# A change to a kernel

A Trainium2 kernel in Tile. Each change is traced through the code before it is run; then its result is given, and at the end why.

## The inputs

From the reference program:

~~~python
D_MODEL = 1024
BATCH = 1
SEQ = 256
DEPTH = 2
GRID_W = 64
CTX_LEN = 256
N_FOURIER_GROUPS = 4
FOURIER_GROUP = 128
FOURIER_WIDTH = N_FOURIER_GROUPS * FOURIER_GROUP
N_Q_HEADS = 8
N_KV_HEADS = 2
HEAD_DIM = 64
GROUP = N_Q_HEADS // N_KV_HEADS
ATTN_WIDTH = N_Q_HEADS * HEAD_DIM
KV_WIDTH = N_KV_HEADS * HEAD_DIM
WINDOW = 128
BLOCK = 128
ROPE_BASE = 10000.0
OFF_Q = FOURIER_WIDTH
OFF_K = OFF_Q + ATTN_WIDTH
OFF_V = OFF_K + KV_WIDTH
OFF_G = OFF_V + KV_WIDTH
IN_WIDTH = OFF_G + 2 * D_MODEL
D_FF_DENSE = 2816
N_EXPERTS = 8
TOP_K = 2
D_FF_EXPERT = 3584
N_DENSE = (DEPTH + 1) // 2
N_MOE = DEPTH // 2
N_MOD = 6
EPS = 1e-6
NEG = -1e30
kernel_name = "hybrid_fourier_swa_moe_dit"
_drawn_inputs = setup_inputs
def setup_inputs(seed: int = 0) -> dict:
    key = jax.random.key(seed)
    ks = jax.random.split(key, 21)
    f32 = jnp.float32
    nrm = lambda k, shp, s: jax.random.normal(k, shp, f32) * s
    D = D_MODEL
    return {
        "x": nrm(ks[0], (BATCH, SEQ, D), 1.0),
        "c": nrm(ks[1], (BATCH, D), 1.0),
        "ctx": nrm(ks[2], (BATCH, CTX_LEN, D), 1.0),
        "c_ctx": nrm(ks[3], (D,), 1.0),
        "w_mod": nrm(ks[4], (DEPTH, D, N_MOD * D), 0.5 * D ** -0.5),
        "b_mod": nrm(ks[5], (DEPTH, N_MOD * D), 0.02),
        "norm1_g": 1.0 + nrm(ks[6], (DEPTH, D), 0.02),
        "norm2_g": 1.0 + nrm(ks[7], (DEPTH, D), 0.02),
        "w_in": nrm(ks[8], (DEPTH, D, IN_WIDTH), D ** -0.5),
        "sink": nrm(ks[9], (DEPTH, N_Q_HEADS), 0.5),
        "w_fourier": nrm(ks[10], (DEPTH, FOURIER_WIDTH, D), FOURIER_WIDTH ** -0.5),
        "w_attn": nrm(ks[11], (DEPTH, ATTN_WIDTH, D), ATTN_WIDTH ** -0.5),
        "w_out": nrm(ks[12], (DEPTH, D, D), D ** -0.5),
        "w_gate_d": nrm(ks[13], (N_DENSE, D, D_FF_DENSE), D ** -0.5),
        "w_up_d": nrm(ks[14], (N_DENSE, D, D_FF_DENSE), D ** -0.5),
        "w_down_d": nrm(ks[15], (N_DENSE, D_FF_DENSE, D), D_FF_DENSE ** -0.5),
        "w_router": nrm(ks[16], (N_MOE, D, N_EXPERTS), D ** -0.5),
        "w_gate_e": nrm(ks[17], (N_MOE, N_EXPERTS, D, D_FF_EXPERT), D ** -0.5),
        "w_up_e": nrm(ks[18], (N_MOE, N_EXPERTS, D, D_FF_EXPERT), D ** -0.5),
        "w_down_e": nrm(ks[19], (N_MOE, N_EXPERTS, D_FF_EXPERT, D), D_FF_EXPERT ** -0.5),
        "final_g": 1.0 + nrm(ks[20], (D,), 0.02),
    }
def setup_inputs(seed=0):
    import zlib
    import numpy as np
    out = dict(_drawn_inputs(seed))
    spreads = {}
    factors = {'ctx': 2.942, 'norm1_g': 5.73, 'norm2_g': 4.626, 'sink': 8.0, 'final_g': 2.944}
    for name, (base, spread) in spreads.items():
        noise = np.random.default_rng([zlib.crc32(name.encode()), seed]).standard_normal(out[name].shape)
        drawn = base * np.exp(spread * noise) if base else spread * noise
        out[name] = __import__('jax').numpy.asarray(drawn.astype(out[name].dtype))
    for name, factor in factors.items():
        out[name] = (out[name] * factor).astype(out[name].dtype)
    return out
~~~

## The kernel

This version passes the check below. Parts that the changes do not touch are left out, as marked.

~~~python
# ... lines 1 to 5 stand in the diff
from concourse import mybir
from concourse._compat import with_exitstack
from concourse.masks import make_identity
F32 = mybir.dt.float32
F32R = mybir.dt.float32r
I32 = mybir.dt.int32
AF = mybir.ActivationFunctionType
OP = mybir.AluOpType
AX = mybir.AxisListType
PSUM = bass.MemoryType.PSUM
D = 1024
KC = D // 128
TL = 256
TC = 256
T2 = TL + TC
GRID_W = 64
# ... lines 22 to 25 left out
OFF_Q = 512
OFF_K = 1024
OFF_V = 1152
OFF_G = 1280
IN_W = 3328
FF_D = 2816
NE = 8
# ... lines 33 to 35 left out
NEG = -1e30
ROPE_BASE = 10000.0
def shape_tables():
    f = np.float32
    p = np.arange(128)
    tok = np.arange(TL)
    dd = p % HD
    inv = (f(ROPE_BASE) ** (-(np.arange(16, dtype=f)) / f(16))).astype(f)
    pos = np.where((dd // 32 == 0)[:, None], (tok // GRID_W)[None, :], (tok % GRID_W)[None, :]).astype(f)
    ang = (pos * inv[dd % 16][:, None]).astype(f).astype(np.float64)
# ... lines 46 to 48 left out
    ct = 2 * np.pi * ((np.arange(TL)[:, None] * np.arange(TL)[None, :]) % TL) / TL
    norm = 1.0 / np.sqrt(TL * 128.0)
    ctab = (np.cos(ct) * norm).reshape(2, 128, TL).transpose(1, 0, 2).reshape(128, 512)
    stab = (-np.sin(ct) * norm).reshape(2, 128, TL).transpose(1, 0, 2).reshape(128, 512)
    return np.concatenate(
        [ck, sk, np.cos(cc), np.sin(cc), ctab, stab], axis=1).astype(f)
PACE = ({"attn": 0.75, "mod": 0.3}, {"attn": 0.36, "mod": 0.65})
# ... lines 56 to 61 stand in the diff
def hybrid_kernel(ctx, tc, x, c, ctx_in, c_ctx, w_mod, b_mod, norm1_g, norm2_g, w_in, sink, w_fourier,
                  w_attn, w_out, w_gate_d, w_up_d, w_down_d, w_router, w_gate_e, w_up_e, w_down_e,
                  final_g, tabs, out, dbg=None):
    nc = tc.nc
    V, A, P_, G, S = nc.vector, nc.scalar, nc.tensor, nc.gpsimd, nc.sync
    dbg = dbg or {}
    def dump(name, ap):
        if name in dbg:
            S.dma_start(dbg[name], ap)
    const = ctx.enter_context(tc.tile_pool(name="const", bufs=1))
    rawp = ctx.enter_context(tc.tile_pool(name="raw", bufs=2))
    rA = ctx.enter_context(tc.tile_pool(name="rA", bufs=4))
    hlp = ctx.enter_context(tc.tile_pool(name="hl", bufs=3))
    ctx.enter_context(tc.manual_schedule())
    A_st = ExitStack()
# ... lines 77 to 81 left out
    def step(q):
        while bgq[q]:
            try:
                next(bgq[q][0])
                return True
            except StopIteration:
                bgq[q].pop(0)
# ... lines 89 to 100 left out
    def need(l, unit):
        while done.get((l, unit)) is None and step("mod"):
            pass
    class Stream:
        def __init__(self, units, hlp, look, raw_ahead):
            self.units, self.hlp, self.look = units, hlp, look
            self.slots = itertools.repeat((rawp, "raw"))
            self.raw, self.limb = {}, {}
# ... lines 109 to 117 left out
        def load(self):
            if self.loaded == len(self.units):
                return
            n, parts = self.units[self.loaded]
            pool, tag = next(self.slots)
            t = pool.tile([128, 8, 256], F32, name="raw", tag=tag)
            k0 = 0
            for ap, nk in parts:
                S.dma_start(t[:, k0:k0 + nk, :], ap)
                k0 += nk
            self.raw[self.loaded] = t
            self.loaded += 1
# ... lines 130 to 137 left out
                self.highs = self.hlp.tile([128, 2, 8, 128], F32R, name="wh", tag="wh", bufs=3)
# ... lines 139 to 142 left out
        def low(self):
# ... lines 144 to 148 left out
                self.lows = self.hlp.tile([128, 2, 8, 128], F32R, name="wl", tag="wl", bufs=2)
            lo = self.lows[:, k]
# ... lines 151 to 160 left out
        def take(self):
            while self.split_n <= self.next:
                self.split()
            if self.split_n == self.next + 1:
                self.low()
            r = self.limb.pop(self.next)
            self.next += 1
            return r
    def wcols(w, off_rows, n, c0, width):
        return ap_of(w, off_rows * width + c0, [[width, 128], [128 * width, n], [1, 256]])
    def mm3(stream, ps, wh, wl, ks, acts, start=True, stop=True):
        n = len(ks)
        for i, k in enumerate(ks):
            ah, al = acts[i]
# ... lines 175 to 185 left out
    ones = const.tile([128, 128], F32, name="ones")
# ... lines 187 to 207 left out
    def adaln_units(ps_pool, todo, raw_at, nraw, acc_at, nacc, queue, rows=None, may=None):
        total, first, nv0 = sum(t[2] for t in todo), todo[0], todo[0][2]
# ... lines 210 to 250 left out
        def load(i):
            l, u, nv = todo[i // 8]
            r = raw_at(i)
            queue.dma_start(r, ap_of(w_mod, l * D * NMOD * D + (i % 8) * NMOD * D + u * 512,
                                 [[KC * NMOD * D, 128], [1, 512]]))
            return r
# ... lines 257 to 291 left out
    def make_rstd(src, t0, nt):
        sl = slice(t0, t0 + nt)
# ... lines 294 to 302 left out
        ps = ps_pool.tile([128, 2], F32, name="pst", tag="t", bufs=NT_)
# ... lines 304 to 307 left out
    class Norm:
# ... lines 309 to 321 left out
        def a(self, ch, v):
            if ch >= KC:
                return
            sl = slice(v * 256, (v + 1) * 256)
# ... lines 326 to 335 left out
        def chunk(self, ch, v):
# ... lines 337 to 340 left out
            sl = slice(v * 256, (v + 1) * 256)
# ... lines 342 to 349 left out
    def two(n, nk, acts):
        w = [stream.take(), stream.take()]
        ps = [psA.tile([128, 512], F32, name="psp", tag="mm", bufs=3) for _ in range(2)]
        for k in range(nk):
            ah, al = acts(k)
# ... lines 355 to 363 left out
    def tail(nk, acts, done_with, hooks):
        w = [stream.take() for _ in range(3)]
        ps = [psA.tile([128, 512], F32, name="psp", tag="mm", bufs=3) for _ in range(3)]
        n = 0
        for v in range(2):
            sl = slice(v * 256, (v + 1) * 256)
            for i, (wh, wl) in enumerate(w):
                for k in range(nk):
                    ah, al = acts(k)
# ... lines 373 to 381 left out
    def pair(stream, psA, hh, hl, norm=None, hooks={}):
        w = [stream.take(), stream.take()]
        ps = [psA.tile([128, 512], F32, name="psp", tag="mm", bufs=3) for _ in range(2)]
        for v in range(2) if norm else (None,):
            sl = slice(v * 256, (v + 1) * 256) if norm else slice(0, T2)
# ... lines 387 to 400 left out
    def attention(l, nt, sb, ps_pool, QS, QS_at, KK, VV, o_out, prog, xp):
# ... lines 402 to 407 left out
        def scores(i):
# ... lines 409 to 417 left out
            if t < 2:
                o = (1 - t) * 128
                P_.matmul(ps[:, o:o + 128], ident_r, masks[:, t, :], start=False, stop=False,
                          skip_group_check=True)
# ... lines 422 to 443 left out
        def flip(i):
# ... lines 445 to 449 left out
            hi, lo = PT[j, t]
# ... lines 451 to 457 left out
        def values(j, t):
            k0, k1 = keys(t)
            nk = (k1 - k0) // 128
            hi, lo = PT.pop((j, t))
# ... lines 462 to 517 left out
    def fourier_second(abs_, g, ps_pool, f_out):
        for s, ab in enumerate(abs_):
# ... lines 520 to 524 left out
            sl = slice(s * 256, (s + 1) * 256)
            A.activation(f_out[:, 0, g, sl], ps, AF.Copy)
            V.tensor_tensor(f_out[:, 1, g, sl], ps, f_out[:, 0, g, sl].bitcast(F32), op=OP.subtract)
    def mixer_units(l):
        base = l * D * IN_W
# ... lines 530 to 533 left out
        us = [win(OFF_K)] + [win(c0) for c0 in ((0, OFF_Q) if l else (OFF_Q, 0))] + [win(256)]
# ... lines 535 to 545 left out
    def dense_units():
        us = []
# ... lines 548 to 568 left out
        def __init__(self, nm, pool=rA, tag="half", n=T2):
# ... lines 570 to 576 left out
    psA = psA_st.enter_context(tc.tile_pool(name="psA", bufs=2, space=PSUM))
    with ExitStack() as st:
        ld = st.enter_context(tc.tile_pool(name="ld", bufs=1))
# ... lines 580 to 597 left out
        def limbs(c, i, eng):
            h = ld.tile([128, 4, 256], F32R, name="mh", tag="mh", bufs=4)
            lo = ld.tile([128, 4, 256], F32R, name="ml", tag="ml", bufs=4)
# ... lines 601 to 681 left out
        def take():
            early_w.append(stream.take())
            early.append(psA.tile([128, 512], F32, name="psp", tag="mm", bufs=3) if len(early) < 3 else
                         psA.tile([128, 512], F32, name="psq", tag="s", bufs=2))
        def prods(tiles, chunks):
            for i in tiles:
                wh, wl = early_w[i]
# ... lines 689 to 700 left out
        def make_masks():
# ... lines 702 to 704 left out
            G.affine_select(out=mk[:, 0, :], in_=mk[:, 0, :], pattern=[[-1, 128]], base=0,
                            channel_multiplier=1, compare_op=OP.is_ge, fill=NEG)
            G.affine_select(out=mk[:, 1, :], in_=mk[:, 1, :], pattern=[[1, 128]], base=0,
                            channel_multiplier=-1, compare_op=OP.is_ge, fill=NEG)
# ... lines 709 to 776 left out
    def mixer(l, limbs, r16, psk, psv, when_mixed=None, when_merging=None, pre=(), xp=None, room=None):
# ... lines 778 to 780 left out
        def proj(nn):
            wh, wl = stream.take()
# ... lines 783 to 787 left out
        at = attn_st.enter_context(tc.tile_pool(name=f"attn{l}", bufs=1))
        KK = [[at.tile([128, T2], F32R, name=f"kk{kv}{i}") for i in range(2)] for kv in range(NKV)]
        VV = at.tile([128, 4, NKV, 128], F32R, name="VV")
        QS = {}
        def rotate(dst, ps, nn, scale):
            raw = at.tile([128, 256], F32, name="rraw", tag="rr", bufs=2)
# ... lines 794 to 827 left out
        for kv in range(NKV):
            hi, lo = KK[kv]
# ... lines 830 to 850 left out
        def first(g):
# ... lines 852 to 873 left out
        def gate(pool, tag, bufs, t=None):
# ... lines 875 to 879 left out
        def halves(src):
            for k in range(2):
                wh, wl = stream.take()
# ... lines 883 to 936 left out
    def residual(f, ps, v):
        sl = slice(v * 256, (v + 1) * 256)
        V.scalar_tensor_tensor(xT[:, f, sl], ps[:, sl], ga[:, f, v:v + 1], xT[:, f, sl], op0=OP.mult, op1=OP.add)
    def products(n, nk, acts, ssum, q, first_f, last_f, square=True, after=None):
        def done_with(f, ps):
            for v in range(n // 256):
                residual(f, ps, v)
            if square:
                sum_squares(f, ssum, q(n), 0, n)
            if after:
                after(f)
        f = first_f
        if f == 0:
            for f, ps in enumerate(two(n, nk, acts)):
                done_with(f, ps)
            f = 2
        for f in range(f, last_f):
            wh, wl = stream.take()
            ps = psA.tile([128, 512], F32, name="psp", tag="mm", bufs=3)
            mm3(stream, ps[:, :n], wh, wl, range(nk), [acts(k) for k in range(nk)])
            done_with(f, ps)
# ... lines 958 to 971 left out
    with ExitStack() as st:
        r16 = st.enter_context(tc.tile_pool(name="r16", bufs=2))
# ... lines 974 to 997 left out
        first = tail_and_pair(8, y_at, ssum, sq, A2, mod[0][:, 24:32, :], ring, dg, hh, hl)
# ... lines 999 to 1012 left out
        for a, b in PARTS:
            ah = r16.tile([128, 8, T2], F32R, name="ah", tag="ro")
            al = r16.tile([128, 8, T2], F32R, name="al", tag="ro")
            for j in range(a, b, 2):
                sg = []
                for br in range(2):
                    for k in range(2):
                        if j == 0 and br == 0:
                            ps = first[k]
                        else:
                            wh, wl = stream.take()
# ... lines 1024 to 1026 left out
                            t = ff.tile([128, 512], F32, name="sg", tag="sg", bufs=3)
# ... lines 1028 to 1039 left out
            last = b == 22
# ... lines 1041 to 1045 left out
        ring = [wide(ff, "sg", 3) for _ in range(3)] + [wide(ff, "af", 2)]
        dg = ff.tile([128, 4, 128], F32, name="dg", tag="af", bufs=2)
        psk, psv = tail_and_pair(b - a, a_at, ssum, sq, A1, mod[1][:, 0:8, :], ring, dg, hh, hl)
        dump("x2", xT)
    rawx = ctx.enter_context(tc.tile_pool(name="rawx", bufs=2, side="right"))
    stream.slots = itertools.cycle([(rawx, "rawx")] * 2 + [(rawp, "raw")] * 2)
    stream.load()
    stream.load()
    class Whole:
        def __init__(self, pool, tag, **kw):
            self.t = pool.tile([128, 2048], F32, name="raw", tag=tag, **kw)
        def load(self, ap):
            S.dma_start(self.t.rearrange("p (k n) -> p k n", k=ap.shape[1]), ap)
        def parts(self, n):
            w = 2048 // n
            return [self.t[:, i * w:i * w + w] for i in range(n)]
    class Pair:
        def __init__(self, pool, tags):
            self.t = [pool.tile([128, 1024], F32, name="raw", tag=tag) for tag in tags]
        def load(self, ap):
            k = ap.shape[1] // 2
            for i in range(2):
                S.dma_start(self.t[i].rearrange("p (k n) -> p k n", k=k), ap[:, i * k:i * k + k, :])
        def parts(self, n):
            return self.t
    class Four:
        def __init__(self, tiles):
            self.t = tiles
        def load(self, ap):
            k, m = ap.shape[1], 4 // ap.shape[1]
            for i in range(4):
                S.dma_start(self.t[i].rearrange("p a b -> p (a b)"),
                            ap[:, i // m, (i % m) * 512:(i % m) * 512 + 512])
        def parts(self, n):
            return [t.rearrange("p a b -> p (a b)") for t in self.t]
    class Rows:
        def __init__(self, t):
            self.t = t
        def load(self, ap):
            k = ap.shape[1]
            for i in range(k):
                S.dma_start(self.t[:, i * 8 // k:(i + 1) * 8 // k, :],
                            ap[:, i, :].rearrange("p (h n) -> p h n", n=256))
        def parts(self, n):
            return [self.t[:, i * 8 // n:(i + 1) * 8 // n, :] for i in range(n)]
    def single(pool, tag, **kw):
        return lambda: Whole(pool, tag, **kw)
    BL = ((0, 1024), (1024, 1024), (2048, 1024), (3072, 512))
    NB = len(BL)
    BLOCKS = [(e, b) for e in range(NE) for b in range(NB)]
    def expert_units():
# ... lines 1097 to 1102 stand in the diff
                nk = 2048 // wd
                for w in (w_gate_e, w_up_e):
                    for q in range(KC // nk):
                        us.append(ap_of(w, (e * D + q * nk * 128) * FF_E + f0,
                                        [[FF_E, 128], [128 * FF_E, nk], [1, wd]]))
            if j > 0:
                e, b = BLOCKS[j - 1]
                f0, wd = BL[b]
                for q in range(wd // 256):
# ... lines 1112 to 1118 stand in the diff
        return slot
    class Flow:
        def __init__(self, slots):
            self.us, self.free = units_of_experts, list(slots)
# ... lines 1123 to 1128 stand in the diff
                i, slot = self.n_load, self.free.pop(0)
                if i >= last_unit.get(slot, len(self.us)):
                    continue
                self.raw[i] = slot()
                self.slot[i] = slot
                self.raw[i].load(self.us[i])
                self.n_load += 1
        def add(self, slot):
            self.free.append(slot)
            self.load()
        def high(self):
            if not self.todo:
                i = self.n_high
                if i == len(self.us):
                    return
                self.hi[i] = hlp.tile([128, 2048], F32R, name="eh", tag="wh", bufs=3)
                src = self.raw[i].parts(4 if i == len(self.us) - 1 else 2 if i < 2 else 1)
# ... lines 1146 to 1155 stand in the diff
        def low(self):
            if not self.owed:
                return
# ... lines 1159 to 1171 stand in the diff
                if self.n_low < lows and self.owed:
                    self.low()
                else:
                    self.high()
        def take(self, look=2):
            i = self.next
# ... lines 1178 to 1184 stand in the diff
    before = rawx.tile([128, NE, NE], F32, name="before", bufs=1)
    G.affine_select(out=before, in_=ones[:, 0:64].rearrange("p (a b) -> p a b", a=NE),
                    pattern=[[1, NE], [-1, NE]], base=0, channel_multiplier=0, compare_op=OP.is_gt, fill=0.0)
    rt1 = lambda shape, nm: rawx.tile(shape, F32, name=nm, bufs=1)
    w_scaled = rt1([128, KC, NE], "w_scaled")
    w_sum, lgb, lg = rt1([128, NE], "w_sum"), rt1([128, NE], "lgb"), rt1([128, 2, NE], "lg")
    cmp, eq = (rt1([128, 2, NE, NE], nm) for nm in ("cmp", "eq"))
    w_shift = cmp[:, 0]
    d0, dl0 = (rawx.tile([128, 2, 128], F32R, name=nm, bufs=1) for nm in ("d0", "dl0"))
    xl = xT[:, :, 256:512].rearrange("p c (t i) -> p c t i", t=2)
# ... lines 1195 to 1203 stand in the diff
            V.tensor_scalar(d[:, t, :], slot, at[:, t, e:e + 1], on[:, t, e:e + 1],
                            op0=OP.is_equal, op1=OP.mult)
    late_weights = []
    def gather(es, base, info):
        d, dl, w = d0, dl0, 128 * len(es)
        if es[0] > 1 or base:
            d, dl = (ex.tile([128, 2, 256], F32R, name=nm, tag=tag, bufs=1) for nm, tag in
                     (("d", "ych"), ("dl", "ycl")))
        if es[0] or base:
            for i, e in enumerate(es):
                one_hot(d[:, :, i * 128:i * 128 + 128], e)
                if not base:
                    one_hot(dl[:, :, i * 128:i * 128 + 128], e, True)
        yield
        for e in es:
            if e % 3 == 2:
                x3 = raw3.tile([128, 2, KC, 128], F32R, name="x3", tag="raw3")
                info[e].update(x=[x3[:, 0], x3[:, 1]])
            else:
                info[e].update(x=[xp.tile([128, KC, 128], F32R, name=nm, tag=nm) for nm in ("xh", "xlo")])
        nk = 512 // w
        of = ([(th, d)] + ([] if base else [(tl, dl)]), [(tl, d)])
        for ch in range(0, KC, nk):
            for l in range(2):
# ... lines 1228 to 1233 left out
                for i, e in enumerate(es):
                    A.activation(info[e]["x"][l][:, ch:ch + nk, :], p[:, :, i * 128:i * 128 + 128], AF.Copy)
                yield
        if base:
            dl = d
        else:
            V.tensor_tensor(dl[:, :, :w], dl[:, :, :w].bitcast(F32), d[:, :, :w].bitcast(F32), op=OP.add)
        if late_weights:
            for _ in range(6):
                yield
            yield from late_weights.pop()()
            for _ in range(3):
                yield
        for i, e in enumerate(es):
# ... lines 1248 to 1251 left out
            for t in range(2):
                P_.matmul(p[:, 256:257], di[:, t, :], comb[:, t, e:e + 1], start=(t == 0), stop=(t == 1))
            dT = ex.tile([128, 256], F32R, name="dT", tag="dT", bufs=3)
            cs = mp.tile([128, 1], F32, name="cs", tag="cs", bufs=3)
            A.activation(dT, p[:, 0:256], AF.Copy)
            A.activation(cs, p[:, 256:257], AF.Copy)
            info[e].update(dT=dT, cs=cs)
            yield
    with ExitStack() as st:
        r16 = ctx.enter_context(tc.tile_pool(name="r8", bufs=2, side="right"))
        srow, hrow = [], []
        def rows_of_norm(lp):
            scale_cols(A2, 1, 4, g2col(1), 1)
            V.tensor_tensor(w_scaled, wr, A2[:, :, 0:1].to_broadcast([128, KC, NE]), op=OP.mult)
            V.tensor_tensor(w_shift, wr, mod[1][:, 24:32, 0:1].to_broadcast([128, KC, NE]), op=OP.mult)
            V.tensor_reduce(w_sum, w_shift.rearrange("p k e -> p e k"), AX.X, OP.add)
# ... lines 1268 to 1272 left out
            pb = psA.tile([128, NE], F32, name="pb", tag="t", bufs=NT_)
            P_.matmul(pb, ones, w_sum, start=True, stop=True)
# ... lines 1275 to 1283 left out
        def diagonals(col, q, lp, tag):
            dg = lp.tile([128, 4, 128], F32, name="dg", tag=tag, bufs=1)
            V.tensor_tensor(dg, ident[:, None, :].to_broadcast([128, 4, 128]),
                            col[:, 4 * q:4 * q + 4].to_broadcast([128, 4, 128]), op=OP.mult)
            return dg
        def row(dst, dg):
            p = psA.tile([128, 4, 128], F32, name="prow", tag="t", bufs=NT_)
            P_.matmul(p, ones, dg, start=True, stop=True)
            A.activation(dst, p, AF.Copy)
        xp = ctx.enter_context(tc.tile_pool(name="xp", bufs=2, side="right"))
# ... lines 1294 to 1296 left out
        drain("mod")
        mp = ctx.enter_context(tc.tile_pool(name="mp", bufs=1, side="right"))
        raw3 = ctx.enter_context(tc.tile_pool(name="raw3", bufs=1, side="right"))
        slots_of = [single(raw3, "raw3")] + [single(rA, "half")] * 4 + [single(r16, "ro"), single(raw2, "raw2")]
        slots_of += [single(rawp, "raw")] * 2 + [single(rawx, "rawx")] * 2
        last_unit[slots_of[0]] = unit_at[NB + 2]
# ... lines 1303 to 1315 stand in the diff
        pl = [psA.tile([128, NE], F32, name="pl", tag="s", bufs=2) for _ in range(2)]
        px = {}
        def logits(f):
            for t in range(2):
                P_.matmul(pl[t], xT[:, f, t * 128:(t + 1) * 128], w_scaled[:, f, :],
                          start=(f == 0), stop=(f == KC - 1))
# ... lines 1322 to 1326 left out
        def scaled(q, t):
            V.tensor_tensor(xa[t][q], px[t], srow[q], op=OP.mult)
            A.activation(xl[:, 4 * q:4 * q + 4, t, :], px[t], AF.Copy)
        dgs = []
        slot = cols
        G.iota(slot, pattern=[[1, 128]], base=0, channel_multiplier=0, allow_small_or_imprecise_dtypes=True)
# ... lines 1333 to 1341 left out
        ssum = mg.tile([128, TL], F32, name="ssum", tag="y1", bufs=1)
        products(TL, 8, lambda k: (yh[:, k, :], yl[:, k, :]), ssum,
                 lambda n: mg.tile([128, n], F32, name="sq", tag="sq", bufs=2), 0, 8, after=after)
        flow.add(until(unit_at[2], lambda: Pair(xp, ("xh", "xlo"))))
        flow.high()
# ... lines 1347 to 1354 left out
        for t in range(2):
            V.scalar_tensor_tensor(lg[:, t, :], pl[t], rstd[:, t:t + 1], lgb, op0=OP.mult, op1=OP.add)
        me = lg[:, :, :, None].to_broadcast([128, 2, NE, NE])
        ot = lg[:, :, None, :].to_broadcast([128, 2, NE, NE])
        V.tensor_tensor(cmp, ot, me, op=OP.is_gt)
        V.tensor_tensor(eq, ot, me, op=OP.is_equal)
        V.tensor_tensor(eq, eq, before[:, None].to_broadcast([128, 2, NE, NE]), op=OP.mult)
        V.tensor_tensor(cmp, cmp, eq, op=OP.add)
        V.tensor_reduce(rank, cmp, AX.X, OP.add)
        V.tensor_scalar(sel, rank, 1.5, None, op0=OP.is_lt)
        pp = psA.tile([128, 3, NE], F32, name="pp", tag="t", bufs=NT_)
        P_.matmul(pp[:, 0, :], upto, sel[:, 0, :], start=True, stop=True)
        P_.matmul(pp[:, 1, :], ones, sel[:, 0, :], start=True, stop=False)
        P_.matmul(pp[:, 1, :], upto, sel[:, 1, :], start=False, stop=True)
        P_.matmul(pp[:, 2, :], ones, sel[:, 0, :], start=True, stop=False)
        P_.matmul(pp[:, 2, :], ones, sel[:, 1, :], start=False, stop=True)
        scaled(1, 1)
        flow.add(until(unit_at[NB], lambda: Rows(xT[:, :, 0:256])))
        def normed(q):
            for t in range(2):
                x_ = xa[t][q].rearrange("p k i -> p (k i)")
                V.scalar_tensor_tensor(x_, x_, rstd[:, t:t + 1], hrow[q].rearrange("p k i -> p (k i)"),
                                       op0=OP.mult, op1=OP.add)
                A.activation(th[:, t, q * 512:(q + 1) * 512], x_, AF.Copy)
        def low_limbs(q):
            for t in range(2):
# ... lines 1381 to 1400 stand in the diff
        flow.low()
        flow.high()
        next(g0)
# ... lines 1404 to 1409 stand in the diff
        dump("x3", xT)
    A_st.close()
    with ExitStack() as st:
        ex = st.enter_context(tc.tile_pool(name="ex", bufs=2))
        ga2b = xT[:, :, 0:128]
        fgb = xT[:, :, 128:256]
        slots_of += [single(r16, "ro")]
        flow.free += slots_of[-1:]
        flow.free.append(until(unit_at[NB], lambda: Four(
            [ex.tile([128, 4, 128], F32, name="raw", tag=tag, bufs=n)
             for tag, n in (("yt", 2), ("yt", 2), ("ych", 1), ("ycl", 1))])))
        flow.load()
        def weights():
            mx = mp.tile([128, 2], F32, name="mx")
            V.tensor_reduce(mx, lg, AX.X, OP.max)
            V.tensor_tensor(lg, lg, mx[:, :, None].to_broadcast([128, 2, NE]), op=OP.subtract)
            yield
            A.activation(comb, lg, AF.Exp)
            yield
            V.tensor_tensor(comb, comb, sel, op=OP.mult)
            V.tensor_reduce(mx, comb, AX.X, OP.add)
            V.reciprocal(mx, mx)
            V.tensor_tensor(comb, comb, mx[:, :, None].to_broadcast([128, 2, NE]), op=OP.mult)
        def rows_of_gates():
            dg = []
            for q in range(2):
                dg.append(ex.tile([128, 4, 128], F32, name="dgx", tag="yt"))
                V.tensor_tensor(dg[q], ident[:, None, :].to_broadcast([128, 4, 128]),
                                ga[:, 4 * q:4 * q + 4, 0:1].to_broadcast([128, 4, 128]), op=OP.mult)
            yield
            for q in range(2):
                p = psB.tile([128, 4, 128], F32, name="pgb", tag="t")
                P_.matmul(p, ones, dg[q], start=True, stop=True)
                A.activation(ga2b[:, 4 * q:4 * q + 4, :], p, AF.Copy)
                yield
        def row_of_final_gain():
            rows = []
            for q in range(2):
                r = ex.tile([128, 4, 128], F32, name="fgr", tag="yt")
# ... lines 1449 to 1452 left out
            for q in range(2):
                p = psB.tile([128, 4, 128], F32, name="pfg", tag="t", bufs=2)
                P_.matmul(p.rearrange("p k i -> p (k i)"), ones[0:1, :], rows[q], start=True, stop=True)
                A.activation(fgb[:, 4 * q:4 * q + 4, :], p, AF.Copy)
                yield
        def scatter(py, info):
            yt = []
            for q in range(2):
                yt.append(ex.tile([128, 4, 128], F32, name="yt", tag="yt"))
# ... lines 1462 to 1464 left out
            for q in range(2):
                yh = ex.tile([128, 4, 128], F32R, name="ych", tag="ych", bufs=1)
                yl = ex.tile([128, 4, 128], F32R, name="ycl", tag="ycl", bufs=1)
                A.activation(yh, yt[q], AF.Copy)
                yield
                V.tensor_tensor(yl, yt[q], yh.bitcast(F32), op=OP.subtract)
                yield
                for t in range(2):
                    p = psB.tile([128, 4, 128], F32, name="psc", tag="t", bufs=2)
                    P_.matmul(p, info["dT"][:, t * 128:(t + 1) * 128], yh, start=True, stop=False)
                    P_.matmul(p, info["dT"][:, t * 128:(t + 1) * 128], yl, start=False, stop=True)
                    V.tensor_tensor(xl[:, 4 * q:4 * q + 4, t, :], xl[:, 4 * q:4 * q + 4, t, :], p, op=OP.add)
                    yield
        last = {}
        def scale_last(q, py, info):
            yt = last[q] = ex.tile([128, 4, 128], F32, name="ytl", tag="yt")
            V.scalar_tensor_tensor(yt, py[q].rearrange("p (k i) -> p k i", k=4), info["cs"],
                                   ga2b[:, 4 * q:4 * q + 4, :], op0=OP.mult, op1=OP.mult)
        def finish(info):
            xg = {}
            def to_tokens(t, q):
                xs = xl[:, 4 * q:4 * q + 4, t, :]
                p = psB.tile([128, 4, 128], F32, name="psc", tag="t", bufs=2)
                P_.matmul(p, info["dT"][:, t * 128:(t + 1) * 128].bitcast(F32), last[q], start=True, stop=True)
                V.tensor_tensor(xs, xs, p, op=OP.add)
                sq = ex.tile([128, 4, 128], F32, name="sq", tag="sg", bufs=1)
                A.activation(sq, xs, AF.Square, accum_out=ssq[:, q, t:t + 1])
            def norm(t):
                V.tensor_tensor(ss4[:, t:t + 1], ssq[:, 0, t:t + 1], ssq[:, 1, t:t + 1], op=OP.add)
                make_rstd(ss4[:, t:t + 1], t, 1)
            def gain(t):
                xg[t] = ex.tile([128, 4, 128], F32, name="xg", tag=("eah", "sg")[t], bufs=1)
                V.tensor_tensor(xg[t], xl[:, 0:4, t, :], fgb[:, 0:4, :], op=OP.mult)
            def write(t):
                fo = ex.tile([128, 4, 128], F32, name="fo", tag=("eal", "yt")[t], bufs=1 + t)
                V.scalar_tensor_tensor(fo, xl[:, 4:8, t, :], rstd[:, t:t + 1], fgb[:, 4:8, :],
                                       op0=OP.mult, op1=OP.mult)
                A.activation(xg[t], xg[t], AF.Copy, scale=rstd[:, t:t + 1])
# ... lines 1503 to 1510 left out
            gain(0)
            gain(1)
            norm(1)
            write(0)
            write(1)
        def experts(base, flow):
# ... lines 1517 to 1524 stand in the diff
                for _ in range(3):
                    next(g)
            act, aT, py = {}, {}, {}
            end = len(BLOCKS)
            due, point = [], [0]
            def at(n, f):
                due.append((point[0] + n, f))
            def pass_point():
                point[0] += 1
                for x in [x for x in due if x[0] <= point[0]]:
# ... lines 1535 to 1543 stand in the diff
                        P_.matmul(ps, x[:, k, :], w[:, c:c + 512], start=(start and ps_id[i] not in seen),
# ... lines 1545 to 1557 stand in the diff
                eb = []
                def copy():
# ... lines 1560 to 1568 stand in the diff
            for j in range(end + 1):
                if j < end:
                    e, b = BLOCKS[j]
                    wd = BL[b][1]
                    nk = 2048 // wd
                    if j == NB and base == 0:
                        bgq["attn"].append(rows_of_gates())
                    if j == 2:
                        bgq["attn"].append(gather([1], base, info))
                    if j == 17 and base == 0:
# ... lines 1579 to 1589 stand in the diff
                    sg = []
                    for br, ps in enumerate((pg, pu)):
                        nu = KC // nk
                        for q in range(nu):
                            unit(e, [(ps[:, h:h + 512], q * nk + k, k * wd + h)
                                     for k in range(nk) for h in range(0, wd, 512)],
                                 xh, xlo, q == 0, q == nu - 1, 0 if j == 0 and br == 0 and q == 0 else 2)
                            if j == 0 and br == 0:
                                if q < 2:
                                    next(g)
                                elif q == 2:
                                    bgq["attn"].insert(0, g)
                        if br == 0 and j > 0:
                            transpose_act(act.pop(j - 1), aT, j - 1, base)
# ... lines 1604 to 1615 stand in the diff
                        at(3 if near else 5, times if br else silu)
                if j > 0:
                    e, b = BLOCKS[j - 1]
                    wd = BL[b][1]
                    ah, al = aT.pop(j - 1)
                    if b == 0:
                        py = [psB.tile([128, 512], F32, name=f"py{q}", tag=f"y{q}", bufs=1) for q in range(2)]
                    if j == end:
                        drain("attn")
                    for q in range(wd // 256):
                        tg = [(py[z], 2 * q + fc, fc * 1024 + z * 512) for fc in range(2) for z in range(2)]
                        stop = b == NB - 1 and q == wd // 256 - 1
                        if j == end and stop:
# ... lines 1629 to 1638 stand in the diff
                            unit(e, tg, ah, al, b == 0 and q == 0, stop)
                        if j == end - 1 and q == 2:
                            transpose_act(act.pop(j), aT, j, base)
                    if j < end and b == NB - 1:
                        drain("attn")
                        bgq["attn"].append(scatter(py, info[e]))
            drain("attn")
        def transpose_act(a, aT, j, base):
            e, b = BLOCKS[j]
            n = BL[b][1] // 128
            tags = ("eah", "eal") if j < len(BLOCKS) - 1 else ("ych", "ycl")
            ah, al = (ex.tile([128, n, 128], F32R, name=tag, tag=tag, bufs=1) for tag in tags)
            for k0 in range(0, n, 4):
                p = psB.tile([128, 4, 128], F32, name="pat", tag="t", bufs=2)
                for k in range(4):
# ... lines 1654 to 1663 stand in the diff
        if not dbg.get("no_over"):
            n_most = nc.values_load(most[0:1, 0:1], min_val=0, max_val=TL)
            with tc.If(n_most > 128):
                experts(128, Flow(slots_of))
_INS = ['x', 'c', 'ctx', 'c_ctx', 'w_mod', 'b_mod', 'norm1_g', 'norm2_g', 'w_in', 'sink', 'w_fourier',
        'w_attn', 'w_out', 'w_gate_d', 'w_up_d', 'w_down_d', 'w_router', 'w_gate_e', 'w_up_e', 'w_down_e',
        'final_g']
def kernel(**inputs):
    import concourse.bacc as bacc
    from concourse.bass_utils import run_bass_kernel_spmd
# ... lines 1674 to 1679 left out
    args.append(nc.dram_tensor("out_0", (1, TL, D), F32, kind="ExternalOutput").ap())
# ... lines 1681 to 1684 left out
~~~

## The check

Each version is built for the chip and then run in the instruction-level simulator with its race detector on. The run must end, and the outputs must be finite and agree with the reference within bounds. A version can fail by a data race, a semaphore race, a deadlock, NaN or inf, wrong values, a read of memory that it has not written, or a refusal by the build. The simulator fills memory that was never written with NaN and refuses most reads of bytes that still belong to an earlier tile. Tile gives a tile its slot at its first write; tiles of one tag take their slots in the order in which the code first writes them, while other ready work may be reordered; a deadlock over slots is found when the kernel is built.

## Change 1, to the kernel above

~~~diff
--- before.py
+++ after.py
@@ -1,5 +1,5 @@
 import itertools
-from contextlib import ExitStack
+from contextlib import ExitStack, nullcontext
 import numpy as np
 import concourse.bass as bass
 import concourse.tile as tile
@@ -56,6 +56,7 @@
 LAG = (9, 20)
 NT_ = 3
 NTAB = 2 * 256 + 256 + 1024
+FEW = 64
 def ap_of(t, off, pat):
     return bass.AP(tensor=t.tensor, offset=t.offset + off, ap=pat)
 @with_exitstack
@@ -1097,6 +1098,8 @@
         us = []
         for j in range(len(BLOCKS) + 1):
             unit_at.append(len(us))
+            if j < len(BLOCKS) and j > 1 and BL[BLOCKS[j][1]][1] == 1024:
+                whole[len(us) + 2] = BLOCKS[j][0]
             if j < len(BLOCKS):
                 e, b = BLOCKS[j]
                 f0, wd = BL[b]
@@ -1112,7 +1115,7 @@
                     us.append(ap_of(w_down_e, (e * FF_E + f0 + q * 256) * D,
                                     [[D, 128], [128 * D, 2], [1, D]]))
         return us
-    unit_at = []
+    unit_at, whole = [], {}
     last_unit = {}
     def until(unit, slot):
         last_unit[slot] = unit
@@ -1123,6 +1126,7 @@
             self.raw, self.slot, self.hi, self.lo = {}, {}, {}, {}
             self.n_load = self.n_high = self.n_low = self.next = 0
             self.todo, self.owed = [], []
+            self.tokens = None
             self.load()
         def load(self):
             while self.free and self.n_load < len(self.us):
@@ -1146,10 +1150,15 @@
                 wd = 2048 // len(src)
                 self.todo = [(i, x, slice(wd * k, wd * k + wd), k == len(src) - 1) for k, x in enumerate(src)]
             i, x, sl, last = self.todo.pop(0)
-            A.activation(self.like(self.hi[i][:, sl], x), x, AF.Copy)
+            with self.if_split(i):
+                A.activation(self.like(self.hi[i][:, sl], x), x, AF.Copy)
             self.owed.append((i, x, sl, last))
             if last:
                 self.n_high += 1
+        def if_split(self, i):
+            return tc.If(self.tokens[whole[i]] > FEW) if self.goes_whole(i) else nullcontext()
+        def goes_whole(self, i):
+            return self.tokens is not None and i in whole and len(self.raw[i].parts(1)) == 1
         @staticmethod
         def like(t, x):
             return t.rearrange("p (k n) -> p k n", k=x.shape[1]) if len(x.shape) == 3 else t
@@ -1159,13 +1168,17 @@
             i, x, sl, last = self.owed.pop(0)
             if i not in self.lo:
                 self.lo[i] = hlp.tile([128, 2048], F32R, name="el", tag="wl", bufs=2)
-            V.tensor_tensor(self.like(self.lo[i][:, sl], x), x, self.like(self.hi[i][:, sl], x).bitcast(F32),
-                            op=OP.subtract)
+            with self.if_split(i):
+                V.tensor_tensor(self.like(self.lo[i][:, sl], x), x, self.like(self.hi[i][:, sl], x).bitcast(F32),
+                                op=OP.subtract)
             if last:
                 self.n_low += 1
-                del self.raw[i]
-                self.free.append(self.slot.pop(i))
-                self.load()
+                if not self.goes_whole(i):
+                    self.release(i)
+        def release(self, i):
+            del self.raw[i]
+            self.free.append(self.slot.pop(i))
+            self.load()
         def upto(self, highs, lows):
             highs, lows = min(highs, len(self.us)), min(lows, len(self.us))
             while self.n_low < lows or self.n_high < highs:
@@ -1178,7 +1191,7 @@
             self.upto(i + 1, i + 1)
             self.upto(i + 1 + look, i + min(look, 1) + 1)
             self.next += 1
-            return self.hi.pop(i), self.lo.pop(i)
+            return self.hi.pop(i), self.lo.pop(i), i in self.raw and self.raw[i].parts(1)[0]
     units_of_experts = expert_units()
     wr = const.tile([128, KC, NE], F32, name="wr")
     S.dma_start(wr, ap_of(w_router, 0, [[NE, 128], [128 * NE, KC], [1, NE]]))
@@ -1195,9 +1208,9 @@
     upto = rawx.tile([128, 128], F32, name="upto", bufs=1)
     G.affine_select(out=upto, in_=ones, pattern=[[1, 128]], base=0, channel_multiplier=-1,
                     compare_op=OP.is_gt, fill=0.0)
-    upper = const.tile([128, 1], F32, name="upper")
-    G.memset(upper, 0.0)
-    G.memset(upper[64:128, :], -1.0)
+    back = const.tile([128, 128], F32R, name="back")
+    G.affine_select(out=back, in_=ones, pattern=[[1, 128]], base=64, channel_multiplier=-1,
+                    compare_op=OP.is_equal, fill=0.0)
     def one_hot(d, e, low=False):
         at, on = (posl, sel_few) if low else (pos, sel)
         for t in range(2):
@@ -1303,13 +1316,15 @@
         flow = Flow(slots_of)
         th = mp.tile([128, 2, D], F32R, name="th")
         tl = mp.tile([128, 2, D], F32R, name="tl")
-        pos, sel, comb, rank, sel_few = (mp.tile([128, 2, NE], F32, name=nm) for nm in
-                                         ("pos", "sel", "comb", "rank", "sel_few"))
+        sel, comb, rank, sel_few = (mp.tile([128, 2, NE], F32, name=nm) for nm in
+                                    ("sel", "comb", "rank", "sel_few"))
         posl = rank
         most = mp.tile([128, 1], I32, name="most")
         counts = mp.tile([128, NE], I32, name="counts")
         cnt = mp.tile([128, 1], F32, name="cnt")
-        few, keep = (mp.tile([128, NE], F32, name=nm) for nm in ("few", "keep"))
+        at_of = mp.tile([128, 3, NE], F32, name="at_of")
+        pos = at_of[:, 0:2, :]
+        few = mp.tile([128, NE], F32, name="few")
         gate_cols(1, 2, 0.5, 1)
         xa = [[lp.tile([128, 4, 128], F32, name="xa", tag="U" if q else "ab", bufs=2) for q in range(2)]
               for t in range(2)]
@@ -1381,20 +1396,22 @@
                 sl = slice(q * 512, (q + 1) * 512)
                 V.tensor_tensor(tl[:, t, sl], xa[t][q].rearrange("p k i -> p (k i)"), th[:, t, sl].bitcast(F32),
                                 op=OP.subtract)
+        V.tensor_copy(at_of, pp)
+        V.tensor_copy(counts, at_of[:, 2, :])
+        one_hot(d0, 0)
         normed(0)
-        V.tensor_copy(pos, pp[:, 0:2, :])
-        one_hot(d0, 0)
-        V.tensor_scalar(few, pp[:, 2, :], 64.5, None, op0=OP.is_lt)
+        V.tensor_scalar(few, at_of[:, 2, :], FEW + 0.5, None, op0=OP.is_lt)
         V.tensor_scalar(posl, pos, 64.0, None, op0=OP.add)
         V.tensor_tensor(sel_few, sel, few[:, None, :].to_broadcast([128, 2, NE]), op=OP.mult)
         one_hot(dl0, 0, True)
-        V.tensor_copy(counts, pp[:, 2, :])
         low_limbs(0)
-        V.tensor_scalar(keep, few, upper, 1.0, op0=OP.mult, op1=OP.add)
-        V.tensor_reduce(cnt, pp[:, 2, :], AX.X, OP.max)
         psA_st.close()
         psB = ctx.enter_context(tc.tile_pool(name="psB", bufs=2, space=PSUM))
         info0 = [{} for _ in range(NE)]
+        tokens = [nc.values_load(counts[0:1, e:e + 1], min_val=0, max_val=TL,
+                                 engines=[mybir.EngineType.PE, mybir.EngineType.DVE, mybir.EngineType.Activation])
+                  for e in range(NE)]
+        flow.tokens = tokens
         g0 = gather([0], 0, info0)
         next(g0)
         next(g0)
@@ -1404,6 +1421,7 @@
         flow.low()
         normed(1)
         low_limbs(1)
+        V.tensor_reduce(cnt, at_of[:, 2, :], AX.X, OP.max)
         V.tensor_copy(most, cnt)
         gate_cols(1, 5, 1.0, 1)
         mixer_st[1].close()
@@ -1517,8 +1535,6 @@
             info = info0 if base == 0 else [{} for _ in range(NE)]
             if base == 0:
                 g = g0
-                tokens = [nc.values_load(counts[0:1, e:e + 1], min_val=0, max_val=TL,
-                                         engines=[mybir.EngineType.PE]) for e in range(NE)]
             else:
                 V.tensor_scalar(pos, pos, -128.0, None, op0=OP.add)
                 g = gather([0], base, info)
@@ -1535,9 +1551,9 @@
                     due.remove(x)
                     x[1]()
             def unit(e, targets, hi, lo, first, last, look=2):
-                wh, wl = flow.take(look)
+                at_ = flow.next
+                wh, wl, raw = flow.take(look)
                 pass_point()
-                x1, x2 = hi, lo
                 def products(x, w, start, stop):
                     seen = set()
                     for i, (ps, k, c) in enumerate(targets):
@@ -1545,13 +1561,24 @@
                                   stop=(stop and ps_id[i] not in ps_id[i + 1:]))
                         seen.add(ps_id[i])
                 ps_id = [t[0].offset + id(t[0].tensor) for t in targets]
-                products(x1, wh, first, False)
+                def split_products(n):
+                    products(hi, wh, first, False)
+                    if n == 3:
+                        products(lo, wh, False, False)
+                    products(hi, wl, False, last)
                 if base:
-                    products(x2, wh, False, False)
+                    split_products(3)
+                elif raw is not False:
+                    with tc.If(tokens[e] > FEW) as many:
+                        split_products(3)
+                    with many.Else():
+                        products(hi.bitcast(F32), raw, first, last)
+                    flow.release(at_)
                 else:
-                    with tc.If(tokens[e] > 64):
-                        products(x2, wh, False, False)
-                products(x1, wl, False, last)
+                    products(hi, wh, first, False)
+                    with tc.If(tokens[e] > FEW):
+                        products(lo, wh, False, False)
+                    products(hi, wl, False, last)
                 pass_point()
                 tick()
             def fold(ps, wd, e, when):
@@ -1560,9 +1587,10 @@
                     eb.append(ex.tile([128, 1024], F32R, name="eb", tag="eb", bufs=1))
                     A.activation(eb[0][:, :wd], ps[:, :wd], AF.Copy)
                 def add():
-                    for c in range(0, wd, 512):
-                        P_.matmul(ps[:, c:c + 512], info[e]["back"], eb[0][:, c:c + 512], start=False, stop=True,
-                                  skip_group_check=True)
+                    with tc.If(tokens[e] <= FEW):
+                        for c in range(0, wd, 512):
+                            P_.matmul(ps[:, c:c + 512], back, eb[0][:, c:c + 512], start=False, stop=True,
+                                      skip_group_check=True)
                 if not base:
                     at(when[0], copy)
                     at(when[1], add)
@@ -1579,11 +1607,6 @@
                         bgq["attn"].append(row_of_final_gain())
                     if b == (2 if e == 1 else 1) and e % 2 and e + 2 < NE:
                         bgq["attn"].append(gather([e + 1, e + 2], base, info))
-                    if b == 0 and not base:
-                        info[e]["back"] = ex.tile([128, 128], F32R, name="back", tag="back", bufs=2)
-                        G.affine_select(out=info[e]["back"], in_=few[:, e:e + 1].to_broadcast([128, 128]),
-                                        pattern=[[1, 128]], base=64, channel_multiplier=-1,
-                                        compare_op=OP.is_equal, fill=0.0)
                     xh, xlo = info[e]["x"]
                     pg = psB.tile([128, 1024], F32, name="pgt", tag="g", bufs=1)
                     pu = psB.tile([128, 1024], F32, name="pup", tag="u", bufs=1)
@@ -1604,12 +1627,9 @@
                         def silu(ps=ps, wd=wd):
                             sg.append(ex.tile([128, 1024], F32, name="sg", tag="sg", bufs=1))
                             A.activation(sg[0][:, :wd], ps[:, :wd], AF.Silu)
-                        def times(ps=ps, wd=wd, e=e, j=j, sg=sg):
+                        def times(ps=ps, wd=wd, j=j, sg=sg):
                             s = sg[0][:, :wd]
-                            if base:
-                                V.tensor_tensor(s, s, ps[:, :wd], op=OP.mult)
-                            else:
-                                V.scalar_tensor_tensor(s, s, keep[:, e:e + 1], ps[:, :wd], op0=OP.mult, op1=OP.mult)
+                            V.tensor_tensor(s, s, ps[:, :wd], op=OP.mult)
                             act[j] = s
                         near = j == end - 1 and br == 1
                         fold(ps, wd, e, (1, 2) if near else (1, 4))
@@ -1629,10 +1649,11 @@
                             w = flow.take()
                             for z in range(2):
                                 for x, wx in ((ah, w[0]), (al, w[0]), (ah, w[1])):
-                                    for fc in range(2):
-                                        P_.matmul(py[z], x[:, 2 * q + fc, :],
-                                                  wx[:, fc * 1024 + z * 512:fc * 1024 + z * 512 + 512],
-                                                  start=False, stop=(wx is w[1] and fc == 1))
+                                    with tc.If(tokens[e] > FEW) if x is al and not base else nullcontext():
+                                        for fc in range(2):
+                                            P_.matmul(py[z], x[:, 2 * q + fc, :],
+                                                      wx[:, fc * 1024 + z * 512:fc * 1024 + z * 512 + 512],
+                                                      start=False, stop=(wx is w[1] and fc == 1))
                                 scale_last(z, py, info[e])
                             finish(info[e])
                         else:
@@ -1654,10 +1675,13 @@
                     P_.transpose(p[:, k, :], a[:, (k0 + k) * 128:(k0 + k + 1) * 128], ident)
                 h, lo = ah[:, k0:k0 + 4, :], al[:, k0:k0 + 4, :]
                 A.activation(h, p, AF.Copy)
-                V.tensor_tensor(lo, p, h.bitcast(F32), op=OP.subtract)
-                if not base:
-                    V.scalar_tensor_tensor(h[:, :, 64:128], lo[:, :, 0:64].bitcast(F32), few[:, e:e + 1],
-                                           h[:, :, 64:128].bitcast(F32), op0=OP.mult, op1=OP.add)
+                if base:
+                    V.tensor_tensor(lo, p, h.bitcast(F32), op=OP.subtract)
+                else:
+                    with tc.If(tokens[e] > FEW) as many:
+                        V.tensor_tensor(lo, p, h.bitcast(F32), op=OP.subtract)
+                    with many.Else():
+                        V.tensor_tensor(h[:, :, 64:128], p[:, :, 0:64], h[:, :, 0:64].bitcast(F32), op=OP.subtract)
             aT[j] = (ah, al)
         late_weights.append(weights)
         experts(0, flow)
~~~

### Trace

1. The hunks in order.
- Imports `nullcontext`; adds `FEW = 64`.
- `expert_units` fills `whole[len(us) + 2]` for blocks with j > 1 and width 1024.
- `Flow` gains `tokens`, `if_split`, `goes_whole`, `release`; the high copy (`hi`, tag `wh`) and the low subtract (`lo`, tag `wl`) go under `tc.If`; `take` returns a third value.
- `upper` goes; `back` becomes one `const` tile [128,128] F32R.
- `pos` becomes a view of `at_of` [128,3,NE]; `keep` goes.
- `pp` is copied once to `at_of`; `counts`, `few`, `cnt` read the copy; `tokens` is loaded earlier, on PE, DVE and ACT.
- `unit` gains an If/Else path with an F32 matmul on `raw`.
- `fold.add` goes under `tc.If(tokens[e] <= FEW)`; the per-expert `back` goes.
- `times` loses `keep`.
- The last unit skips the `al` products for few tokens.
- `transpose_act` writes `lo` only for many tokens, else writes `h[:, :, 64:128]`.

2. Which units go whole? For width 1024, `nk = 2`, `KC // nk = 4`, so gate units sit at `unit_at[j]` + 0..3. Index +2 is gate unit q = 2. For j = 2 (e = 0, b = 2): `unit_at` runs 0, 8, 20, so `whole[22] = 0`. j = 3 has width 512 and is skipped. The last entry is j = 30 (e = 7, b = 2). In `unit`, q = 2 of `br == 0` gives `first` False and `last` False, and `e` equals `whole[i]`. Producer and consumer test the same `tokens[e]`.

3. Is `raw` truthy only for whole units? `take` runs `upto(i + 1, i + 1)`, so the last `low` of unit i has run. A unit that is not whole is deleted by `release(i)` there, giving `False`. A whole unit stays in `self.raw`, and `unit` calls `flow.release(at_)`. `goes_whole` needs `len(parts(1)) == 1`: true for `Whole` and `Rows`, false for `Pair` (2) and `Four` (4). `Rows` would give a 3-D `raw`, and `w[:, c:c + 512]` would slice the wrong axis. `Rows` is limited by `until(unit_at[NB], ...)`; `unit_at[3] = 32`, `unit_at[4] = 32 + 4 + 4 = 40`. The only whole index below 40 is 22. Which slot loads unit 22 depends on the order of `free` and on the `flow.high()` and `flow.low()` calls before it; this is not decided here.

4. The second pass builds `Flow(slots_of)` with `tokens = None`: `goes_whole` is false, every unit is released in `low`, and `base` takes `split_products(3)`, the old three products. That path is unchanged, and the last unit's guard becomes `nullcontext()` when `base` is set.

5. Reads of tiles written under a condition. For few tokens `hi[22]` and `lo[22]` stay unwritten; their readers are `split_products(3)` inside `tc.If(tokens[e] > FEW)`. The Else branch reads `hi.bitcast(F32)`, which is `xh`, written in `gather`, and `raw`, written by its DMA. `al` is written only for many tokens; its readers are `products(lo, wh, ...)` under the same If, and the last unit's `(al, w[0])`, now guarded. No unguarded read of an unwritten tile is found. With 512 routed tokens over 8 experts the mean is 64, so both branches are likely to run.

6. Values of the whole path. `d` holds tokens at slots 0..63; with `few`, `dl` picks the low limbs at `posl = pos + 64`. So `xh` carries high limbs in columns 0..63 and low limbs in 64..127. One F32 matmul against `raw` replaces `xh·wh + xh·wl`; it is the same sum. Both operands are F32 in SBUF, the output is 512 columns of `pg`, and `start` is False after q = 0 set the bits in both banks. The accumulation holds.

7. The fold. The old select had `in_=few`, the new one `in_=ones`, with the same pattern: it keeps 1 where `64 + i - p == 0`, so out row i gains `eb` row i + 64 for i < 64. For many tokens the old matrix was zero; now the matmuls are skipped. `G.affine_select` wrote an F32R `back` on GpSimd in SBUF before too, and it is written at allocation, ahead of any `add`.

8. Dropping `keep`. Rows 64..127 of `s` are no longer zeroed for few tokens; they hold silu(lo·Wg)·(lo·Wu), finite. After the transpose these are columns 64..127 of `p` and `h`. The old line added `lo[:, :, 0:64]` to zeros. The Else branch overwrites `h[:, :, 64:128]` with `p[:, :, 0:64] - h[:, :, 0:64]`, the same low limb. It has one PSUM input, and its output and SBUF input are disjoint columns. It follows `A.activation(h, p, AF.Copy)` by a read of `h`, so ACT and DVE do not touch that bank together. The stale rows never reach the down products.

9. `at_of`. `V.tensor_copy(at_of, pp)` comes after all five `pp` matmuls and before `one_hot(d0, 0)` reads `pos`. `counts` is written before the `values_load`. The later `V.tensor_scalar(pos, pos, -128.0, ...)` touches rows 0:2 only, after `cnt` has read row 2. `tokens` is loaded on PE, DVE and ACT, the three engines that have work inside the new Ifs; no DMA is inside one.

10. Slots. `self.hi[i]` and `self.lo[i]` are created outside the If and first written inside it; `al` likewise. An If is scheduled as one unit, so its slot must be free on entry. `wl` has 2 slots: `take` for i = 21 writes `lo[22]` with `lo[21]` live, and `lo[20]`'s last reader, `products(hi, wl, ...)`, is earlier in the code. `wh` has 3 slots: `hi[22]` is written in `take` of 20, after the products of 19. `al` (`eal`, 1 slot) of j − 1 is written after the down units of j − 2, which end iteration j − 1. No slot waits on later code.

11. The delayed release holds one raw slot longer. The products of unit 22 need `hi[22]`, `lo[22]` or `raw[22]`, all loaded earlier. The DMA that reuses the slot is traced in `release`, after the If/Else that reads it, so Tile records the write-after-read. `take(22)` looks ahead to unit 24, which must already be loaded; about ten slots circulate, and one held slot leaves that met.

12. Space. `back` adds 512 B to `const` while `ex` loses two slots of 512 B; the total cannot be formed from the printed lines. Eight values now live in registers on three engines; the Trainium skill does not say how many are available.

13. Weighing. No printed line gives a certain fault. The riskiest new access is the read of `al` and of `hi[i]`, `lo[i]` when their writes are skipped; `with tc.If(tokens[e] > FEW)` around each reader, the last unit included, closes it. Left open are the slot of unit 22, SBUF space during the mixer and register use, each of which would show as a refusal at the build. The forecast is a pass.

Verdict before the run: it passes the check (chance of passing: 62 in 100).

### Result

The version passed the check.

## Why change 1 passed

A near version read memory that it had not written, or went out of bounds:

~~~text
RuntimeError: Attempt to read data for sbuf tensor ycl_16578 (id: 2151) accessed memory that's potentially conflicting with
  - ycl_16025 (line 1485, id: 2071)
~~~

From that version to this one:

~~~diff
--- before.py
+++ after.py
@@ -1650,8 +1650,9 @@
                             for z in range(2):
                                 for x, wx in ((ah, w[0]), (al, w[0]), (ah, w[1])):
-                                    for fc in range(2):
-                                        P_.matmul(py[z], x[:, 2 * q + fc, :],
-                                                  wx[:, fc * 1024 + z * 512:fc * 1024 + z * 512 + 512],
-                                                  start=False, stop=(wx is w[1] and fc == 1))
+                                    with tc.If(tokens[e] > FEW) if x is al and not base else nullcontext():
+                                        for fc in range(2):
+                                            P_.matmul(py[z], x[:, 2 * q + fc, :],
+                                                      wx[:, fc * 1024 + z * 512:fc * 1024 + z * 512 + 512],
+                                                      start=False, stop=(wx is w[1] and fc == 1))
                                 scale_last(z, py, info[e])
                             finish(info[e])
~~~

The change makes the write of `al` conditional. In `transpose_act`, `V.tensor_tensor(lo, p, h.bitcast(F32), op=OP.subtract)` runs, when `base` is 0, only under `tc.If(tokens[e] > FEW)`, and the Else branch writes only `h[:, :, 64:128]`. Every reader of `al` therefore needs the same test. `unit` has it around `products(lo, wh, False, False)`. The last down unit bypasses `unit` and loops over `((ah, w[0]), (al, w[0]), (ah, w[1]))` itself. It is kept right by `with tc.If(tokens[e] > FEW) if x is al and not base else nullcontext():`.

The near version lacked that guard. For the last block the tags are `("ych", "ycl")`, so `al` is likely `ycl_16578`. The refusal implies that the Else branch ran for expert 7, which left `al` unwritten. Its single slot still belonged to `ycl_16025`, likely the `yl` of an earlier `scatter`. The deciding rule is the check's, shown in the message: most reads of bytes that still belong to an earlier tile are refused, this matmul's read among them. The same unguarded matmuls stood in the kernel before the change, protected by the unconditional write of `lo`.

On a chip the near version would likely add stale `ycl` bytes times `w[0]` into `py` (not run). The simulator pass settles nothing about the chip.

The trace in hindsight. Step 5 decided it: it listed the readers of `al` and found the last unit's `(al, w[0])` guarded. Step 13 named that read among the riskiest. Step 5's list of the readers of `hi[22]` is incomplete: the subtract in `low` reads it too, and `with self.if_split(i):` guards that read.

Step 10 is false for the last block: "`al` (`eal`, 1 slot) of j − 1 is written after the down units of j − 2". Block 31 uses tag `ycl` and is transposed at `j == end - 1 and q == 2`, after three of block 30's four down units.

The values 8, 20, 32, 40 and `whole[22]` recount correctly. Step 3 left the slot of unit 22 undecided, step 12 rested on left-out lines, and step 11's "about ten slots" was a guess. The pass settles the slot of unit 22, SBUF space and register use for this build.

To carry over. When a tile's write moves under `tc.If`, list every reader of that tile, including special-case code that bypasses the common helper, such as a last iteration. Check that each reader sits under the same condition.
